# A change to a kernel

A Trainium2 kernel in raw Bass. Each change is traced through the code before it is run; then its result is given, and at the end why.

## The inputs

From the reference program:

~~~python
D_MODEL = 1024
BATCH = 1
SEQ = 256
DEPTH = 2
HEAD_DIM_ATTN = 64
N_HEADS_SB = 8
N_HEADS_DIL = 8
WIDTH_SB = N_HEADS_SB * HEAD_DIM_ATTN
WIDTH_DIL = N_HEADS_DIL * HEAD_DIM_ATTN
ATTN_WIDTH = WIDTH_SB + WIDTH_DIL
DIL_CONFIGS = ((128, 1), (512, 4), (2048, 16))
Q_BLOCK = 128
NUM_BUCKETS = 32
MAX_DISTANCE = 2048
N_HEADS_MLSTM = 8
HEAD_DIM_MLSTM = D_MODEL // N_HEADS_MLSTM
MLSTM_WIDTH = N_HEADS_MLSTM * HEAD_DIM_MLSTM
MLSTM_CHUNK = 128
CONV_WIDTH = 4
FORGET_BIAS_LO = 3.0
FORGET_BIAS_HI = 6.0
D_FF = 2816
N_EVEN = (DEPTH + 1) // 2
N_ODD = DEPTH // 2
EPS = 1e-6
N_EVEN_2 = (DEPTH + 1) // 2
N_ODD_2 = DEPTH // 2
HEAD_DIM = 64
NEG = -1e30
BIG = 1e30
NORM_EPS = 1e-6
N_BUCKETS = 32
MAX_DISTANCE_2 = 1024
N_BIAS_HEADS = 8
NSA_HEADS = 8
NSA_KV_HEADS = 2
NSA_GROUP = NSA_HEADS // NSA_KV_HEADS
CMP_LEN = 32
CMP_STRIDE = 16
CMP_HIDDEN = 256
SLC_BLOCK = 64
SLC_TOPN = 16
NSA_WINDOW = 512
NSA_QBLOCK = 128
MOBA_HEADS = 8
MOBA_BLOCK = 256
MOBA_TOPK = 3
MLA_HEADS = 4
def setup_inputs(seed=0):
    out = dict(first_inputs(seed))
    for name, value in second_inputs(seed + 1).items():
        if name != "x":
            out[name + "_2"] = value
    return out
def setup_inputs(seed=0):
    import zlib
    import numpy as np
    out = dict(_drawn_inputs(seed))
    spreads = {}
    factors = {'mlstm_head_g': 3.473,
     'rel_table_2': 3.129,
     'final_norm_2': 8.362,
     'norm_mix_2': 8.0,
     'norm_ffn_2': 3.498,
     'nsa_pos_k_2': 8.0,
     'nsa_pos_v_2': 8.0,
     'nsa_ck_w1_2': 4.53,
     'nsa_ck_w2_2': 5.074,
     'mla_q_norm_2': 8.0,
     'mla_kv_norm_2': 8.0,
     'mla_w_q_up_2': 3.111,
     'swa_sinks_2': 46.57}
    for name, (base, spread) in spreads.items():
        noise = np.random.default_rng([zlib.crc32(name.encode()), seed]).standard_normal(out[name].shape)
        drawn = base * np.exp(spread * noise) if base else spread * noise
        out[name] = jnp.asarray(drawn.astype(out[name].dtype))
    for name, factor in factors.items():
        out[name] = (out[name] * factor).astype(out[name].dtype)
    return out
~~~

## The kernel

This version passes the check below. Parts that the changes do not touch are left out, as marked.

~~~python
import math
from contextlib import ExitStack
import numpy as np
import concourse.bass as bass
from concourse import mybir
F32 = mybir.dt.float32
F32R = mybir.dt.float32r
ALU = mybir.AluOpType
ACT = mybir.ActivationFunctionType
AX = mybir.AxisListType
P = 128
T = 256
TT = T // P
D = 1024
# ... lines 15 to 28 left out
GAINBUFS = 4
# ... lines 30 to 41 left out
C_IDENT = 0
# ... lines 43 to 98 left out
def build(nc, I, out):
    ctx = ExitStack()
    with ctx:
# ... lines 102 to 112 left out
        nrm = sb("nrm", [P, TT, D])
# ... lines 114 to 116 left out
        gain = [sb(f"gain{i}", [P, D]) for i in range(GAINBUFS)]
# ... lines 118 to 135 left out
        stat = sb("stat", [P, 8])
        order = sb("group_order", [P, 4], mybir.dt.int32)
        psum = ctx.enter_context(nc.psum_tensor("psum", [P, 8, 512], F32))
# ... lines 139 to 159 left out
        dve_step = sem("dve_step")
        const_in = sem("const_in")
        x_in = sem("x_in")
        gain_in = [sem(f"gain{i}_in") for i in range(GAINBUFS)]
# ... lines 164 to 179 left out
        summed = sem("squares_summed")
# ... lines 181 to 191 left out
        x_added = sem("x_added")
        tile_done = sem("token_tile_done")
        scaled = sem("outputs_scaled")
        normed = sem("normed")
# ... lines 196 to 220 left out
        ident = const[:, C_IDENT:C_IDENT + P]
# ... lines 222 to 406 left out
        STAGES = []
# ... lines 408 to 460 left out
        for kind, _, more in stream:
# ... lines 462 to 483 left out
        def diagonal(s, t):
            g = sum(u for _, _, u in STAGES[:s])
            return gain[g % GAINBUFS][:, P * (t + 1):P * (t + 2)]
        def shifted_part(q):
            return nrm[:, q // 2, 512 * (q % 2):512 * (q % 2) + 512].rearrange("p (a b) -> p a b", a=4)
        def shifts_before(s):
            return sum(by_columns(j - 1) and STAGES[j - 1][1][0] is not None for j in range(1, s))
        def gate_after(s):
            return next(r for r in range(s, len(STAGES)) if STAGES[r][0] == "residual")
        COLUMNS = {sum(u for _, _, u in STAGES[:s]) for s in range(len(STAGES)) if by_columns(s)}
        ada_w = [big[:, SLOT * i:SLOT * (i + 1)].rearrange("p (k n) -> p k n", k=KT) for i in range(2)]
        ada_sum = [big[:, 2 * SLOT + D * i:2 * SLOT + D * (i + 1)] for i in range(2)]
        ada_bias = aux[0:1, 0:D]
        ADA_PIECES = {1: (0,), 2: (1, 2), 3: (3,), 4: (4, 5), 5: (6,), 6: (7, 8), 7: (9,), 8: (10, 11)}
        ADA_TURNS = {0: [(0, 0)], 1: [(0, 3)], 2: [(1, 0)], 3: [(1, 3)]}
        JOINED = [s > 0 and (name, STAGES[s - 1][0]) in (("norm", "residual"), ("final", "residual"),
                                                         ("turn", "norm"), ("ffn", "turn"), ("project", "turn"), ("moe", "router"), ("router", "turn"),
                                                         ("latent", "project"),
                                                         ("ffn", "setup"), ("outproj", "turn"),
                                                         ("residual", "ffn"), ("residual", "outproj"),
                                                         ("residual", "moe"))
                  for s, (name, _, _) in enumerate(STAGES)] + [False]
        CROSSED = [3 * (s - sum(JOINED[1:s + 1])) for s in range(len(STAGES) + 1)]
        def boundary(eng, s):
            if not JOINED[s]:
# ... lines 509 to 511 left out
        def ran(s, *names):
            return sum(n in names for n, _, _ in STAGES[:s])
        block = ctx.enter_context(nc.Block())
        @block.sync
        def _(sp):
# ... lines 517 to 533 left out
            for kind, what, more in stream:
                if kind == "one":
                    load(n, what, more)
                    n += 1
                elif kind == "ffn":
# ... lines 539 to 550 left out
        def _(pool):
            def load_gain(k):
                if k >= GAINBUFS:
                    pool.wait_ge(gain_used, k - GAINBUFS + 1)
                src = GAINS[k] if len(GAINS[k].shape) == 2 else GAINS[k].rearrange("(a n) -> a n", a=1)\
                    .broadcast_to([P, D])
                if k in COLUMNS:
                    pool.dma_start(gain[k % GAINBUFS][:, 0:KT], GAINS[k].rearrange("(k p) -> p k", p=P),
                                   allow_slow_non_contiguous=True)\
                        .then_inc(gain_in[k % GAINBUFS], 16)
                else:
                    pool.dma_start(gain[k % GAINBUFS][:, :], src).then_inc(gain_in[k % GAINBUFS], 16)
            def load_bias(kind):
                at = rowbuf[kind].offset + 127
# ... lines 565 to 619 left out
            for g in range(1, GAINBUFS):
                load_gain(g)
            g = GAINBUFS
            for s, (name, args, used) in enumerate(STAGES):
# ... lines 624 to 631 left out
                if name == "project" and args[0] != "attn":
                    pool.wait_ge(turn_low, 4 * ran(s, "turn"))
# ... lines 634 to 677 left out
        for name, args, _ in STAGES:
# ... lines 679 to 682 left out
            n_sq += 2 if name in ("norm", "final") or (name == "residual" and args[0] == "norm") else 0
        SPLIT0 = [PIECE0[s] - sum(raw_pieces(n, a) for n, a, _ in STAGES[:s])
                  for s in range(len(STAGES))]
        SPREAD0 = [sum(a[0] in ("ada", "gate") for n, a, _ in STAGES[:s] if n in ("norm", "residual"))
# ... lines 687 to 701 left out
        def early_after(s):
            return early(s + 4) if STAGES[s + 1][0] == "residual" else []
        def lows_ready(s):
            return 1 if s >= 4 and STAGES[s - 4][0] == "moe" else len(early(s))
        def wait_tile(eng, s, t):
            if t == 0:
                eng.wait_ge(tile_done, ran(s, "residual") + 1)
            elif STAGES[s - 1][0] == "moe":
                eng.wait_ge(returned, WINDOWS * ran(s, "moe"))
            else:
                eng.wait_ge(piece_used, PIECE0[s])
        NORMED = [sum(n == "residual" and a[0] == "norm" for n, a, _ in STAGES[:s]) for s in range(len(STAGES))]
        def k_gate(s):
            return sum(n == "residual" and a[0] == "gate" for n, a, _ in STAGES[:s])
# ... lines 716 to 719 left out
        def wait_gain(eng, g):
            eng.wait_ge(gain_in[g % GAINBUFS], 16 * (g // GAINBUFS + 1))
# ... lines 722 to 733 left out
        y_sum = [bias_cols[:, D * w:D * (w + 1)] if w < 3 else wide[:, :, :, :].rearrange("p a h w -> p (a h w)")
                 [:, 4096 + D * (w - 3):4096 + D * (w - 2)] for w in range(WINDOWS)]
        y_h, y_l = ([t[:, :, :].rearrange("p k t -> p (k t)")[:, D * i:D * (i + 1)] for i in range(2)] for t in (xh, xl))
# ... lines 737 to 770 left out
        def _(pe):
# ... lines 772 to 789 left out
            def x_half(s, half):
                pe.wait_ge(turn_low, 4 * (ran(s, "turn") - 1) + 3 + half)
            def setup(s, k):
                pe.wait_ge(extra_in, EXTRA["setup"])
                pe.transpose(psum[:, 0, 0:8], aux[0:8, 16:144], ident[0:8, 0:8])
# ... lines 795 to 797 left out
            def turn_pads():
                pe.wait_ge(setup_dve, 3)
                for i in range(2):
                    for t in range(TT):
                        lo, at = 383 - P * t, 32 * i + 8 * t
                        pe.transpose(psum[:, 4, at:at + 8], pad_m[i][:, lo + 1:lo + 1 + P], ident[0:8, 0:8])
                        last = pe.transpose(psum[:, 4, at + 16:at + 24], pad_b[i][:, lo:lo + P], ident[0:8, 0:8])
                last.then_inc(setup_pe, 1)
            def flip_pads():
                pe.wait_ge(setup_dve, 4)
                mm(psum[:, 5, 0:64], const[:, C_FLIP:C_FLIP + P], small[:, S_PAD:S_PAD + 64], True, True)\
                    .then_inc(setup_pe, 1)
# ... lines 810 to 817 stand in the diff
                        f = (4 * half + i) * P
                        if s and by_columns(s - 1):
                            last = mm(psum[:, q, i * P:(i + 1) * P], x[:, t, f:f + P],
                                      diagonal(s - 1, t), True, True)
                        else:
                            last = pe.transpose(psum[:, q, i * P:(i + 1) * P], nrm[:, t, f:f + P], ident)
                    last.then_inc(turned, 1)
                if s and by_columns(s - 1):
                    spread_vector(GAIN0[gate_after(s)], 6).then_inc(spread_pe, 1)
            def route_products(turn_, t):
                tokens = slice(t * P, (t + 1) * P)
                for kt in range(KT):
                    if kt % 4 == 0:
                        pe.wait_ge(turn_low, 4 * turn_ + 2 * t + kt // 4 + 1)
                    last = three(psum[0:E, 0, tokens], both((rw_high, rw_low), slice(0, P), slice(E * kt, E * kt + E)),
                                 both(xs, slice(0, P), kt, tokens), kt == 0, kt == KT - 1)
                return last
            def ffn(s, k, chunks):
# ... lines 836 to 838 left out
                def gate_up_products(c):
                    if c >= 2:
                        pe.wait_ge(hidden, h0 + steps * (c - 1))
                    for which, bank in (("g", GB + c % 2), ("u", UB + c % 2)):
# ... lines 843 to 845 left out
                        for f in range(2):
                            for kt in range(KT):
                                if c == 0 and which == "g" and f == 0 and kt % 4 == 0:
                                    x_half(s, kt // 4)
                                last = three(psum[:, bank, f * T:(f + 1) * T],
                                             both(w, slice(0, P), kt, slice(f * P, (f + 1) * P)),
                                             both(xs, slice(0, P), kt, slice(0, T)), kt == 0, kt == KT - 1)
                        last.then_inc(piece_used, 1)
                def down_products(c):
# ... lines 855 to 858 left out
                    def product(f, t, half):
                        return three(psum[:, 2 * t + half, :],
                                     both(h, slice(0, P), f, slice(t * P, (t + 1) * P)),
                                     both(w, slice(0, P), f, slice(half * 512, (half + 1) * 512)),
# ... lines 863 to 880 left out
            def project(s, k, name):
                widths = WIDTHS[name]
                for j, pieces in enumerate(PROJ[name]):
# ... lines 884 to 889 left out
                    for kind, c, m, _, _ in pieces:
                        rows, n_blocks = min(m, P), max(1, m // P)
                        for t in range(TT if kind in ("N", "V", "J") else n_blocks):
                            for kt in range(KT):
                                if j == 0 and kt % 4 == 0:
                                    x_half(s, kt // 4)
                                if kind in ("N", "V", "J"):
                                    rows, width, a, b = P, m, both(xs, slice(0, P), kt, slice(t * P, (t + 1) * P)), \
                                        both(w, slice(0, P), kt, slice(c, c + m))
                                else:
                                    width, b, a = T, both(xs, slice(0, P), kt, slice(0, T)), \
                                        both(w, slice(0, P), kt, slice(c + t * P, c + t * P + rows))
# ... lines 902 to 910 left out
            def turn_latents():
                pe.wait_ge(lat_dve, 1)
                for t in range(TT):
                    for i in range(2):
                        pe.transpose(psum[:, 4, i * T + t * P:i * T + (t + 1) * P],
                                     big_n(O_CQ, 256)[:, t, i * P:(i + 1) * P], ident)
                    last = pe.transpose(psum[:, 5, t * P:(t + 1) * P], big_n(O_CKV, P)[:, t, :], ident)
                last.then_inc(lat_pe, 1)
            def outproj(s, k):
                for j in range(4):
# ... lines 921 to 923 left out
                    for t in range(TT):
                        for kt in range(KT):
                            if j == 0 and kt % 4 == 0:
                                pe.wait_ge(turn_low, 4 * ran(s, "turn") - 4 + 2 * t + kt // 4 + 1)
                            last = three(psum[:, 2 * t + j // 2, (j % 2) * 256:(j % 2 + 1) * 256],
                                         both(xs, slice(0, P), kt, slice(t * P, (t + 1) * P)),
                                         both(w, slice(0, P), kt, slice(0, 256)), kt == 0, kt == KT - 1)
# ... lines 931 to 966 left out
            def soft_attention(s, k, names):
# ... lines 968 to 977 left out
                def turn_probs(name, p, side):
# ... lines 979 to 983 left out
                    for i in range(3):
                        last = pe.transpose(psum[:, 2 + side, i * P:(i + 1) * P],
                                            wide[:, 0, h, i * P:(i + 1) * P], ident)
                    last.then_inc(p_turned, 1)
                def values(name, p, side):
# ... lines 989 to 993 left out
                    pt, c = PT[side], slice(h * a["dv"], (h + 1) * a["dv"])
# ... lines 995 to 1018 left out
            def turn_gates():
                pe.wait_ge(extra_in, EXTRA["mlstm"])
                pe.transpose(psum[:, 4, 0:64], aux[0:64, 16:144], ident[0:64, 0:64]).then_inc(gates_pe, 1)
            def gate_columns():
                pe.wait_ge(gates_act, 2)
                for t in range(TT):
                    pe.transpose(psum[:, 7, 8 * t:8 * t + 8], aux[0:8, A_G + t * P:A_G + (t + 1) * P], ident[0:8, 0:8])
                    last = pe.transpose(psum[:, 7, 16 + 8 * t:24 + 8 * t],
                                        aux[0:8, A_F + t * P:A_F + (t + 1) * P], ident[0:8, 0:8])
                last.then_inc(gates_pe, 1)
            def mlstm(s, k):
                def products(h):
                    if h >= 2:
                        pe.wait_ge(ml_dve, 4 * (h - 1))
                    mm(psum[:, h % 2, 0:T], spread(ident[0:8, h], 1, P), aux[0:8, A_L:A_L + T], True, True)\
# ... lines 1034 to 1050 left out
            def spread_vector(g, bank):
                wait_gain(pe, g)
                for half in range(2):
                    last = mm(psum[:, bank + half, :], const[:, C_ONES:C_ONES + P],
                              gain[g % GAINBUFS][:, half * 512:(half + 1) * 512], True, True)
                return last
            def column_vector(g, at):
                wait_gain(pe, g)
                for f in range(KT):
                    last = mm(psum[:, 4, at + f:at + f + 1], gain[g % GAINBUFS][:, f * P:(f + 1) * P],
                              const[:, C_ONES:C_ONES + 1], True, True)
                return last
            def norm(s, k, m):
                if m is not None:
# ... lines 1065 to 1072 left out
            def residual(s, k, kind, coef):
                if k == 0:
                    turn_pads()
            def turn_positions():
                pe.wait_ge(extra_in, EXTRA["even"])
                pe.transpose(psum[:, 7, 0:32], aux[0:32, 0:P], ident[0:32, 0:32])
                pe.transpose(psum[:, 7, 32:64], aux[0:32, P:2 * P], ident[0:32, 0:32]).then_inc(comp_pe, 1)
# ... lines 1080 to 1089 left out
            def compressed(s, i):
                if i < 2:
                    hidden_blocks(s, 2 + i)
                if i == 3:
                    pe.wait_ge(comp_act, 1)
                    for part in range(4):
                        at = N_U + P * part
                        last = pe.transpose(psum[:, 7, part * 30:(part + 1) * 30], big[0:30, at:at + P],
                                            ident[0:30, 0:30])
# ... lines 1099 to 1119 left out
                if i == 7:
                    pe.wait_ge(cmp_act, 1)
                    for t in range(TT):
                        last = pe.transpose(psum[:, 7, t * P:(t + 1) * P], cS[:, t].rearrange("p h n -> p (h n)"), ident)
# ... lines 1124 to 1128 left out
            def latent(s, k):
# ... lines 1130 to 1158 left out
                for t in range(TT):
                    pe.transpose(psum[0:64, 2, t * P:(t + 1) * P], big_n(O_KR, 64)[:, t, :], ident)
                pe.wait_ge(lat_dve, 3)
                for h in range(MH):
                    for t in range(TT):
                        at = (h % 2) * T + t * P
                        last = pe.transpose(psum[0:64, 4 + h // 2, at:at + P], qm[:, t, h, P:P + 64], ident)
                last.then_inc(lat_pe, 1)
            def router(s, k):
                route_products(ran(s, "turn") - 1, 1).then_inc(route_pe, 1)
                pe.wait_ge(route_act, k + 1)
                for t in range(TT):
                    last = pe.transpose(psum[:, 1, E * t:E * t + E], route[0:E, R_AFF + t * P:R_AFF + (t + 1) * P],
                                        ident[0:E, 0:E])
# ... lines 1173 to 1184 left out
            def gather(k, part):
# ... lines 1186 to 1189 left out
                for j, bank in enumerate(banks):
# ... lines 1191 to 1194 left out
                    for i in range(per):
                        kt, w = per * j + i, width * P
                        for t in range(TT):
                            for rows in (rows_h, rows_l):
                                last = mm(psum[:, bank, i * w:(i + 1) * w], rows[:, t, kt * P:(kt + 1) * P],
                                          seats_of(t, first, width), t == 0 and rows is rows_h, t == TT - 1 and rows is rows_l)
# ... lines 1201 to 1208 left out
            def moe(s, k, layer):
                n0, b0, a0 = PIECE0[s], BLOCKS * k, (BLOCKS - 1) * k
                def gate_up(q):
                    for which, banks in (("g", GA), ("u", UA)):
                        for half in range(2):
# ... lines 1214 to 1219 left out
                            for w in windows_of(q):
# ... lines 1221 to 1233 left out
                                for i in range(KT // 2):
# ... lines 1235 to 1237 left out
                                    if w < 4:
                                        last = three(psum[:, banks[w == 1], :], window_x(w, kt),
                                                     both(piece, slice(0, P), i, slice(0, FE)), kt == 0, kt == KT - 1)
                                    else:
                                        for c in range(2):
                                            seats = slice(HALF * c, HALF * (c + 1))
# ... lines 1244 to 1247 left out
                def last_down():
# ... lines 1249 to 1252 left out
                    for part in range(2):
                        for f in range(4):
                            if part == 0:
                                piece_in(n + f // 2)
                            last = small_down(h, slot(n + f // 2, DN), f, slice(256 * part, 256 * (part + 1)), YA[0] + part)
# ... lines 1258 to 1267 left out
                def down(q):
                    for half in range(2):
# ... lines 1270 to 1275 left out
                        for w in windows_of(q):
# ... lines 1277 to 1281 left out
                            for i in range(2):
                                f = 2 * half + i
                                if w == 4:
                                    last = small_down(small_hidden, slot(n, DN), f, slice(0, 512), YA[0])
                                    continue
                                for side in range(2):
                                    last = three(psum[:, YA[w == 1] + side, :],
                                                 both(h, slice(0, P), slice(f * P, (f + 1) * P)),
                                                 both(piece, slice(0, P), i, slice(side * 512, (side + 1) * 512)),
                                                 f == 0, f == 3)
                        last.then_inc(piece_used, 1)
                def turn_hidden(q):
                    for w in windows_of(q):
                        pe.wait_ge(moe_hidden, b0 + block_of(q, w) + 1)
                        h = hT[w == 1][:, :, :].rearrange("p f t -> p (f t)")
                        for f in range(4 if w < 4 else 2):
                            last = pe.transpose(psum[:, UA[w == 1], f * P:(f + 1) * P], h[:, f * P:(f + 1) * P], ident)
                        last.then_inc(moe_turned, 1)
                def turn_slots():
# ... lines 1301 to 1303 left out
                    for w in range(WINDOWS):
                        for t in range(TT):
                            at = T * w + P * t
                            last = pe.transpose(psum[:, at // 512, at % 512:at % 512 + P],
                                                seats_of(t, w, 1).bitcast(F32), ident)
                    last.then_inc(slots_turned, 1)
                def give_back_last():
                    w = WINDOWS - 1
                    for part in range(2):
                        pe.wait_ge(half_low, 2 * k + part + 1)
                        at = slice(256 * part, 256 * (part + 1))
                        for t in range(TT):
                            for i, y in enumerate((y_h, y_l)):
                                for side in range(2):
                                    rows = slice(HALF * side, HALF * (side + 1))
# ... lines 1319 to 1355 left out
            fns = {"setup": setup, "turn": turn, "ffn": ffn, "moe": moe, "project": project, "outproj": outproj,
                   "stick": stick, "soft": soft_attention, "mlstm": mlstm, "norm": norm,
                   "residual": residual, "latent": latent, "router": router}
# ... lines 1359 to 1364 left out
        def _(act):
# ... lines 1366 to 1387 left out
            def norm(s, k, m):
                if s == 0:
                    act.wait_ge(x_in, 16)
                for t in range(TT):
                    if JOINED[s]:
                        act.wait_ge(x_added, 2 * ran(s, "residual") - 2 + t + 1)
                    link(act.activation(sq[:, :], x[:, t, :], ACT.Square, accum_out=stat[:, t:t + 1]))
                    root_mean(stat[:, t:t + 1], D).then_inc(squared, 1)
            def turn_columns(s, k):
                g = GAIN0[s - 1]
                cols_ = gain[g % GAINBUFS]
                wait_gain(act, g)
                for q in range(4):
                    tokens = slice((q // 2) * P, (q // 2 + 1) * P)
                    if STAGES[s - 1][1][0] is None:
# ... lines 1403 to 1412 left out
                if by_columns(s - 1):
                    return turn_columns(s, k)
                for q in range(4):
                    f = 4 * (q % 2)
                    act.wait_ge(turned, 4 * k + q + 1)
                    act.activation(xh[:, f:f + 4, (q // 2) * P:(q // 2 + 1) * P],
                                   psum[:, q, :].rearrange("p (a b) -> p a b", a=4), ACT.Copy).then_inc(turn_high, 1)
                    if STAGES[s + 1][0] == "router" and q % 2:
                        token_rows(s, q // 2)
# ... lines 1422 to 1428 stand in the diff
                n0 = PIECE0[s]
                c0, h0 = ffn_bases(k)
                n = 3
                def high_of(which, c):
                    high_part(chunk_piece(n0, which, c, chunks), DN if which == "d" else GU)
                def silu_of_gate(c):
                    act.wait_ge(piece_used, chunk_piece(n0, "g", c, chunks) + 1)
                    if c >= 2:
                        act.wait_ge(hidden, h0 + n * (c - 1))
# ... lines 1438 to 1460 left out
            def moe(s, k, layer):
# ... lines 1462 to 1523 left out
                for side in range(2):
                    at = slice(256 * side, 256 * side + 256)
                    act.wait_ge(half_added, 2 * k + side + 1)
                    act.activation(y_h[0][:, at], y_sum[WINDOWS - 1][:, at], ACT.Copy).then_inc(half_high, 1)
            def project(s, k, name):
# ... lines 1529 to 1532 left out
                for j, pieces in enumerate(PROJ[name]):
# ... lines 1534 to 1537 left out
                    for kind, c, m, dst, scale in pieces:
                        if kind == "N":
                            src = psum[:, b, at:at + TT * m].rearrange("p (t w) -> p t w", t=TT)
                            at += TT * m
                        elif kind == "J":
# ... lines 1543 to 1548 left out
                        elif kind == "V":
                            src = psum[:, b, 0:512].rearrange("p (t h w) -> p t h w", t=TT, h=2)
                        elif kind == "TT":
                            src = psum[:, b, 0:512]
                        elif kind == "T":
                            src = psum[0:m, b, at:at + T]
                            at += T
                        elif kind == "Z":
# ... lines 1557 to 1567 left out
                        if scale is None:
# ... lines 1569 to 1576 left out
            def latent_roots():
                act.wait_ge(proj_read, PROJ_AT["odd"] + 2)
                for t in range(TT):
                    act.activation(nrm[:, t, 0:256], big_n(O_CQ, 256)[:, t, :], ACT.Square,
                                   accum_out=stat[:, t:t + 1])
                    last = act.activation(nrm[:, t, 256:384], big_n(O_CKV, P)[:, t, :], ACT.Square,
                                          accum_out=stat[:, 2 + t:3 + t])
                link(last)
                root_mean(stat[:, 0:2], 256)
                root_mean(stat[:, 2:4], P).then_inc(lat_act, 1)
# ... lines 1587 to 1605 left out
            def residual(s, k, kind, coef):
                if kind == "norm":
                    for t in range(TT):
                        wait_tile(act, s, t)
                        act.activation(sq[:, :], psum[:, 2 * t:2 * t + 2, :].rearrange("p b w -> p (b w)"),
                                       ACT.Square, accum_out=stat[:, t:t + 1]).then_inc(summed, 1)
                        act.wait_ge(summed, 2 * NORMED[s] + t + 1)
                        root_mean(stat[:, t:t + 1], D, halved=coef == 0.5).then_inc(squared, 1)
            def copy_gate(s):
                act.wait_ge(spread_pe, SPREAD0[s] + 1)
                act.activation(gain[GAIN0[s] % GAINBUFS][:, :], psum[:, 6:8, :].rearrange("p b w -> p (b w)"),
                               ACT.Copy).then_inc(gate_copied, 1)
            def stick(s, k):
# ... lines 1619 to 1630 left out
                for t in range(TT):
                    act.activation(nrm[:, t, 0:512], psum[:, 4 + t, :], ACT.Copy)
            def soft_attention(s, k, names):
                run = pairs_of(names)
                for i, (name, p) in enumerate(run):
# ... lines 1636 to 1654 left out
                    if p == a["pairs"] - 1 and a["pad"] is not None:
# ... lines 1656 to 1660 left out
            def mlstm(s, k):
# ... lines 1662 to 1678 left out
                act.activation(stat[:, 7:8], const[:, C_EPS:C_EPS + 1], ACT.Sqrt)
# ... lines 1680 to 1691 left out
            def router(s, k):
                act.wait_ge(route_pe, 3 * k + 1)
                act.activation(route[0:E, R_AFF:R_AFF + T], psum[0:E, 0, 0:T], ACT.Sigmoid).then_inc(route_act, 1)
                link(act.activation(stat[:, 7:8], const[:, C_EPS:C_EPS + 1], ACT.Silu))
                copy_gate(gate_after(s))
            def final(s, k):
                norm(s, k, None)
            ones = const[:, C_ONES:C_ONES + 1]
            fns = {"setup": setup, "norm": norm, "turn": turn, "ffn": ffn, "moe": moe, "project": project,
                   "outproj": outproj, "residual": residual, "stick": stick, "soft": soft_attention,
                   "mlstm": mlstm, "latent": latent, "router": router, "final": final}
            act.wait_ge(const_in, 16)
            for s, (name, args, _) in enumerate(STAGES):
                if name in fns:
                    fns[name](s, INSTANCE[s], *args)
                if name in ("ffn", "moe", "outproj"):
                    act.activation(stat[:, 7:8], const[:, C_EPS:C_EPS + 1], ACT.Sqrt)
                boundary(act, s + 1)
            act.dma_start(out.rearrange("(t p) d -> p t d", p=P), nrm[:, :, :]).then_inc(out_done, 16)
            act.wait_ge(out_done, 16)
        @block.vector
        def _(dve):
# ... lines 1714 to 1718 left out
            def mark(ins, signal, value):
                ins.then_inc(signal, 1)
                dve.wait_ge(signal, value)
            def tt(out_, a, b, op):
                return dve.tensor_tensor(out_, a, b, op)
# ... lines 1724 to 1753 left out
            def copy_pads():
                dve.wait_ge(setup_pe, 2)
                mark(dve.tensor_copy(small[:, S_PAD:S_PAD + 64], psum[:, 4, 0:64]), setup_dve, 4)
# ... lines 1757 to 1762 left out
            def norm_columns(s, k, m):
                g = GAIN0[s]
                cols_ = gain[g % GAINBUFS]
                wait_gain(dve, g)
                if m is not None:
                    dve.wait_ge(spread_pe, SPREAD0[s] + 1)
                    dve.scalar_tensor_tensor(out=cols_[:, KT:2 * KT], in0=psum[:, 4, 0:KT], scalar=1.0,
                                             in1=cols_[:, 0:KT], op0=ALU.add, op1=ALU.mult)
                    link(dve.tensor_copy(cols_[:, 2 * KT:3 * KT], psum[:, 4, KT:2 * KT]))
# ... lines 1772 to 1779 stand in the diff
                g = GAIN0[s - 1]
                cols_ = gain[g % GAINBUFS]
                if STAGES[s - 1][1][0] is None:
                    for q in range(4):
                        tokens = slice((q // 2) * P, (q // 2 + 1) * P)
                        dve.wait_ge(turn_high, 4 * k + q + 1)
                        for i in range(4):
                            f = 4 * (q % 2) + i
                            ins = dve.scalar_tensor_tensor(out=xl[:, f, tokens], in0=psum[:, q, i * P:(i + 1) * P],
# ... lines 1789 to 1792 left out
                else:
                    def low_of(q):
                        f, tokens = 4 * (q % 2), slice((q // 2) * P, (q // 2 + 1) * P)
# ... lines 1796 to 1809 left out
                dve.wait_ge(turn_low, 4 * k + 4)
                for _ in range(STAGES[s - 1][2]):
                    dve.nop().then_inc(gain_used, 1)
            def norm(s, k, m):
                if by_columns(s):
                    return norm_columns(s, k, m)
                g = GAIN0[s]
                wait_gain(dve, g)
                scale, shift = (psum[:, b:b + 2, :].rearrange("p b w -> p (b w)") for b in (4, 6))
                if m is not None:
# ... lines 1820 to 1843 stand in the diff
                    place_pads()
            def turn(s, k):
                if by_columns(s - 1):
                    return turn_columns(s, k)
                if STAGES[s + 1][0] == "outproj" and early(s + 1):
                    low_part(s + 1, PIECE0[s + 1], GU)
                for q in range(4):
                    f = 4 * (q % 2)
                    place = (slice(0, P), slice(f, f + 4), slice((q // 2) * P, (q // 2 + 1) * P))
# ... lines 1853 to 1902 left out
            def moe(s, k, layer):
# ... lines 1904 to 1909 left out
                def gather_rests(part):
                    (hi, lo), _, width, banks, per = gather_parts(part)
                    for j, bank in enumerate(banks):
                        dve.wait_ge(gather_high, gather_count(k, part, j))
                        to = slice(per * j, per * (j + 1))
# ... lines 1915 to 1938 left out
                def add_outputs(q):
                    dve.wait_ge(piece_used, n0 + moe_index("d", q, 1) + 1)
                    for w in windows_of(q):
                        b = YA[w == 1]
                        n = D if w < 4 else D // 2
# ... lines 1944 to 1954 left out
                mark(dve.tensor_copy(weight, psum[:, 5, 16:16 + 4 * WINDOWS]), slot_weights_out, k + 1)
# ... lines 1956 to 1978 left out
                for side in range(2):
                    at = slice(256 * side, 256 * side + 256)
# ... lines 1981 to 1986 left out
                    ins = tt(y_l[0][:, at], total[:, at], y_h[0][:, at].bitcast(F32), ALU.subtract)
                    ins.then_inc(half_low, 1)
            def residual(s, k, kind, coef):
                g = GAIN0[s]
                factor = gain[g % GAINBUFS][:, :]
                if kind == "norm":
                    wait_gain(dve, g)
                else:
                    dve.wait_ge(gate_copied, k_gate(s) + 1)
# ... lines 1996 to 2006 stand in the diff
                        link(ins)
                    if kind == "norm":
                        dve.wait_ge(squared, SQ0[s] + t + 1)
                        link(dve.reciprocal(stat[:, t:t + 1], stat[:, t:t + 1]))
                        ins = dve.scalar_tensor_tensor(out=x[:, t, :], in0=nrm[:, t, :], scalar=stat[:, t:t + 1],
                                                       in1=x[:, t, :], op0=ALU.mult, op1=ALU.add)
                    else:
                        ins = tt(x[:, t, :], x[:, t, :], nrm[:, t, :], ALU.add)
                    ins.then_inc(x_added, 1)
# ... lines 2016 to 2033 left out
            def biased_scores(name, p):
# ... lines 2035 to 2039 left out
                hs = slice(ha, hb + 1, hb - ha)
# ... lines 2041 to 2052 left out
                if a["pad"] is not None:
# ... lines 2054 to 2060 left out
            def scaled_values(name):
# ... lines 2062 to 2066 left out
                if a["pad"] is not None:
# ... lines 2068 to 2072 left out
                if a["gate"] is not None:
                    link(tt(inv, inv, gate_of(a["gate"]), ALU.mult))
                dve.wait_ge(headout, 2 * pairs)
                for t in range(TT):
                    y = psum[:, 4 + t, :].rearrange("p (h w) -> p h w", h=heads)
                    o = nrm[:, t, a["dst"]:a["dst"] + 512].rearrange("p (h w) -> p h w", h=heads)
# ... lines 2079 to 2110 left out
            def gates(j):
                I_, F_, L_, B_, G_ = (aux[0:8, at:at + T] for at in (A_I, A_F, A_L, A_B, A_G))
                if j == 4:
                    dve.wait_ge(gates_pe, 1)
                    mark(dve.tensor_copy(small[:, S_CONVW:S_CONVW + 64], psum[:, 4, 0:64]), gates_dve, 1)
                    dve.wait_ge(proj_read, PROJ_AT["mlstm"] + 1)
                    mark(dve.tensor_scalar(F_, F_, aux[0:8, 1:2], None, ALU.add), gates_dve, 2)
# ... lines 2118 to 2120 left out
                if j == 5:
                    dve.wait_ge(gates_act, 1)
                    mark(dve.tensor_scalar(F_, F_, 0.0, None, ALU.min), gates_dve, 3)
                    mark(tt(F_, F_, L_, ALU.subtract), gates_dve, 4)
                    mark(dve.tensor_tensor_scan(B_, const[0:8, C_ONES:C_ONES + 1].to_broadcast([8, T]), F_, 0.0,
                                                ALU.mult, ALU.add), gates_dve, 5)
                    mark(dve.scalar_tensor_tensor(out=G_, in0=I_, scalar=aux[0:8, 0:1], in1=B_, op0=ALU.add,
                                                  op1=ALU.subtract), gates_dve, 6)
                    mark(dve.tensor_tensor_scan(L_, G_, G_, 0.0, ALU.max, ALU.max), gates_dve, 7)
                    mark(tt(F_, B_, L_, ALU.add), gates_dve, 8)
# ... lines 2131 to 2135 left out
            def convolve(c):
                dve.wait_ge(proj_read, PROJ_AT["mlstm"] + c + 1)
                for step, tap in enumerate((1, 2, 3, 0)):
                    for i, acc in enumerate(conv_sum):
# ... lines 2140 to 2145 left out
                        elif tap:
                            ins = dve.scalar_tensor_tensor(out=acc[:, tap:T], in0=src[:, 0:T - tap], scalar=w,
                                                           in1=acc[:, tap:T], op0=ALU.mult, op1=ALU.add)
                        else:
                            ins = dve.scalar_tensor_tensor(out=src, in0=src, scalar=w, in1=acc, op0=ALU.mult,
                                                           op1=ALU.add)
                        ins.then_inc(gates_dve, 1)
            def mlstm(s, k):
                scale = 1.0 / math.sqrt(P)
                g = GAIN0[s]
                def output_gates():
                    wait_gain(dve, g)
                    for t in range(TT):
                        ins = tt(oM[:, t, :], oM[:, t, :], gain[g % GAINBUFS][:, :], ALU.mult)
                    mark(ins, gain_used, g + 1)
                def gated_outputs(group):
                    hs = slice(4 * group, 4 * group + 4)
# ... lines 2163 to 2166 left out
                for h in range(H):
# ... lines 2168 to 2180 left out
                    mark(tt(e, e, const[:, C_MINCL:C_MINCL + W3], ALU.mult), ml_dve, 4 * h + 3)
# ... lines 2182 to 2196 left out
                for t in range(TT):
                    tt(nrm[:, t, :].rearrange("p (h w) -> p h w", h=H), raw[:, t, :, 0:P], spread(den[:, t, :], 2, P),
                       ALU.mult)
            def positions():
                dve.wait_ge(comp_pe, 1)
                mark(dve.tensor_copy(big[:, N_POS:N_POS + 64], psum[:, 7, 0:64]), comp_dve, 1)
# ... lines 2203 to 2213 left out
            def compressed(i):
# ... lines 2215 to 2222 left out
                if i == 4:
                    dve.wait_ge(comp_pe, 3)
                    for v in range(2):
                        rows, at = slice(64 * v, 64 * v + 64), N_KCMP + 16 * v
# ... lines 2227 to 2229 left out
                if i == 5:
                    dve.wait_ge(cmp_pe, 1)
                    ps = psum[:, 7, 0:256].rearrange("p (g t v n) -> p g t v n", g=4, t=TT, v=2)
                    for v in range(2):
                        heads = slice(4 * v, 4 * v + 4)
# ... lines 2235 to 2250 left out
                if i in (8, 9):
                    t = i - 8
                    part = wide_flat[:, 3072 + 512 * t:3584 + 512 * t].rearrange("p (h w) -> p h w", h=H)
                    o = nrm[:, t, 0:512].rearrange("p (h w) -> p h w", h=H)
                    dve.wait_ge(cmp_pe, 3 + t)
                    ins = tt(part, psum[:, 7, :].rearrange("p (h w) -> p h w", h=H), spread(inv[:, t, :], 2, 64), ALU.mult)
                    mark(ins, cmp_dve, 3 + t)
# ... lines 2258 to 2274 left out
            def latent_columns_turned():
                dve.wait_ge(lat_act, 1)
                link(dve.reciprocal(stat[:, 0:4], stat[:, 0:4]))
                dve.wait_ge(extra_in, EXTRA["odd"])
                for t in range(TT):
                    cq, ckv = big_n(O_CQ, 256)[:, t, :], big_n(O_CKV, P)[:, t, :]
                    dve.scalar_tensor_tensor(out=cq, in0=cq, scalar=stat[:, t:t + 1], in1=aux[:, 0:256],
                                             op0=ALU.mult, op1=ALU.mult)
                    ins = dve.scalar_tensor_tensor(out=ckv, in0=ckv, scalar=stat[:, 2 + t:3 + t], in1=aux[:, 256:384],
# ... lines 2284 to 2306 left out
            def router(s, k):
# ... lines 2308 to 2319 left out
                for t in range(TT):
                    dve.wait_ge(rows_high, 2 * k + t + 1)
                    tt(rows_l[:, t, :].rearrange("p (k q) -> p k q", k=KT),
                       nrm[:, t, :].rearrange("p (q k) -> p k q", k=KT),
# ... lines 2324 to 2384 left out
            def final(s, k):
# ... lines 2386 to 2407 left out
    I = {name: nc.dram_tensor(f"in_{name}", a.shape, F32, kind="ExternalInput").ap() for name, a in arrays.items()}
# ... lines 2409 to 2412 left out
~~~

## The check

Each version is built for the chip and then run in the instruction-level simulator with its race detector on. The run must end, and the outputs must be finite and agree with the reference within bounds. A version can fail by a data race, a semaphore race, a deadlock, NaN or inf, wrong values, a read of memory that it has not written, or a refusal by the build. The simulator fills memory that was never written with NaN and refuses most reads of bytes that still belong to an earlier tile.

## Change 1, to the kernel above

~~~diff
--- before.py
+++ after.py
@@ -810,8 +810,8 @@
             def turn(s, k):
                 for q in range(4):
                     t, half = q // 2, q % 2
-                    if JOINED[s] and half == 0:
-                        pe.wait_ge(normed, 2 * ran(s, "norm") - 2 + t + 1)
+                    if JOINED[s] and q != 1:
+                        pe.wait_ge(normed, 3 * ran(s, "norm") - 3 + max(q, 1))
                     if q == 2 and STAGES[s + 1][0] == "router":
                         route_products(k, 0)
                     for i in range(4):
@@ -1422,7 +1422,7 @@
             def token_rows(s, t):
                 if t == 1:
                     link(act.activation(stat[:, 7:8], const[:, C_EPS:C_EPS + 1], ACT.Sigmoid))
-                act.wait_ge(normed, 2 * ran(s, "norm") - 2 + t + 1)
+                act.wait_ge(normed, 3 * ran(s, "norm") - 3 + 2 * t + 1)
                 act.activation(rows_h[:, t, :].rearrange("p (k q) -> p k q", k=KT),
                                nrm[:, t, :].rearrange("p (q k) -> p k q", k=KT), ACT.Copy).then_inc(rows_high, 1)
             def ffn(s, k, chunks):
@@ -1772,8 +1772,8 @@
                 for t in range(TT):
                     dve.wait_ge(squared, SQ0[s] + t + 1)
                     link(dve.reciprocal(stat[:, t:t + 1], stat[:, t:t + 1]))
-                    mark(dve.tensor_scalar(diagonal(s, t), ident, stat[:, t:t + 1], None, ALU.mult),
-                         normed, 2 * ran(s, "norm", "final") + t + 1)
+                    dve.tensor_scalar(diagonal(s, t), ident, stat[:, t:t + 1], None, ALU.mult).then_inc(normed, t + 1)
+                    dve.wait_ge(normed, 3 * ran(s, "norm", "final") + 2 * t + 1)
                 if k == 1:
                     place_pads()
             def turn_columns(s, k):
@@ -1820,24 +1820,21 @@
                     weight = gain[g % GAINBUFS][:, :]
                     dve.wait_ge(spread_pe, SPREAD0[s] + 1)
                     link(dve.scalar_tensor_tensor(out=weight, in0=scale, scalar=1.0, in1=weight, op0=ALU.add, op1=ALU.mult))
+                done = 3 * ran(s, "norm", "final")
                 for t in range(TT):
-                    if m is None:
-                        if JOINED[s]:
-                            dve.wait_ge(x_added, 2 * ran(s, "residual") - 2 + t + 1)
-                        tt(nrm[:, t, :], x[:, t, :], gain[g % GAINBUFS][:, :], ALU.mult)
                     dve.wait_ge(squared, SQ0[s] + t + 1)
                     link(dve.reciprocal(stat[:, t:t + 1], stat[:, t:t + 1]))
-                    if m is None:
-                        ins = dve.tensor_scalar(nrm[:, t, :], nrm[:, t, :], stat[:, t:t + 1], None, ALU.mult)
-                    else:
-                        ins = dve.scalar_tensor_tensor(out=nrm[:, t, :], in0=x[:, t, :], scalar=stat[:, t:t + 1],
-                                                       in1=gain[g % GAINBUFS][:, :], op0=ALU.mult, op1=ALU.mult)
-                    done = 2 * (ran(s, "norm", "final")) + t + 1
-                    if m is None:
-                        mark(ins, normed, done)
-                    else:
+                    halves = [slice(0, D)] if t == 0 else [slice(0, 512), slice(512, D)]
+                    for part in halves:
+                        ins = dve.scalar_tensor_tensor(out=nrm[:, t, part], in0=x[:, t, part], scalar=stat[:, t:t + 1],
+                                                       in1=gain[g % GAINBUFS][:, part], op0=ALU.mult, op1=ALU.mult)
+                        if m is None:
+                            ins.then_inc(normed, 1)
+                    if m is not None:
                         link(ins)
-                        mark(tt(nrm[:, t, :], nrm[:, t, :], shift, ALU.add), normed, done)
+                        for part in halves:
+                            tt(nrm[:, t, part], nrm[:, t, part], shift[:, part], ALU.add).then_inc(normed, 1)
+                    dve.wait_ge(normed, done + 2 * t + 1)
                 for _ in range(1 if m is None else 3):
                     dve.nop().then_inc(gain_used, 1)
                 if k == 1:
@@ -1996,11 +1993,7 @@
                 for t in range(TT):
                     y = psum[:, 2 * t:2 * t + 2, :].rearrange("p b w -> p (b w)")
                     wait_tile(dve, s, t)
-                    if kind == "norm":
-                        dve.wait_ge(summed, 2 * NORMED[s] + t + 1)
-                        ins = tt(nrm[:, t, :], y, factor, ALU.mult)
-                    else:
-                        ins = tt(nrm[:, t, :], y, factor, ALU.mult)
+                    ins = tt(nrm[:, t, :], y, factor, ALU.mult)
                     if t == TT - 1:
                         mark(ins, gain_used, g + 1)
                     else:
~~~

### Trace

1. The diff, hunk by hunk.
- PE `turn`: waits on `normed` at q = 0, 2, 3 with base `3 * ran(s, "norm") - 3`, in place of waits at q = 0, 2 with base 2n − 2.
- ACT `token_rows`: the wait on `normed` becomes base + `2 * t + 1`.
- DVE `norm_columns`: the diagonal write increments `normed` by `t + 1`, then waits for `3 * ran(...) + 2 * t + 1`.
- DVE `norm`: the two-step path for `m is None` becomes one `scalar_tensor_tensor`; tile 1 is split into two 512-column halves of `nrm`, `x`, `gain`, `shift`; three increments of `normed` per stage; the `x_added` wait is removed.
- DVE `residual`: the wait `dve.wait_ge(summed, 2 * NORMED[s] + t + 1)` before the read of PSUM banks 2t, 2t+1 is removed.

2. Increments of `normed` in `norm`. With n earlier norm stages, `done = 3n`. At t = 0 one part adds 1, giving 3n+1, and the wait is `done + 1`. At t = 1 two parts add 1 each, giving 3n+2 and 3n+3, and the wait is `done + 3`. For `m is not None` the increments sit on the `shift` adds, with the same totals. First norm: 1, 2, 3. Second: 4, 5, 6. Each wait equals a value the stage reaches.

3. Increments in `norm_columns`. t = 0 adds 1 (3n+1, wait 3n+1); t = 1 adds 2 (3n+3, wait `2*1+1` = 3n+3). The stage total is 3, matching step 2, so mixed sequences of the two forms keep the base 3n.

4. PE `turn`. At the turn after norm number n, `ran(s, "norm")` = n+1, so the base is 3n. q = 0 waits 3n+1 and reads `nrm[:, 0, 0:512]`; q = 1 reads `nrm[:, 0, 512:1024]`, covered by the same wait since tile 0 is written whole. q = 2 waits 3n+2 and reads `f` = 0..511 of tile 1, the first half; q = 3 waits 3n+3 for columns 512..1023. Can 3n+2 be met by the wrong increment? Both come from VectorE, whose queue is strict FIFO per the Trainium skill, page "PSUM — Partial Sum Buffer", so the first half supplies it. For a by-columns norm, q = 2 needs `diagonal(s - 1, 1)`; the counter jumps from 3n+1 to 3n+3 on that write alone, so `wait_ge` at 3n+2 passes only after it. The wait value 3n+2 is never held exactly in that case; only one increment can carry the counter past it, so no ambiguity of source arises. PE counts `"norm"` and DVE counts `"norm", "final"`; `final` is the last stage, so the counts agree.

5. ACT `token_rows`. t = 0 waits 3n+1 and reads all of `nrm[:, 0, :]`; t = 1 waits 3n+3 and reads all of tile 1, both halves done. DVE's `final` (lines 2386 to 2407) is left out; whether it counts `normed` at two per stage cannot be read from the printed lines.

6. The removed `x_added` wait in `norm`. The new instruction reads `x[:, t, part]`, written by the residual's last instruction on DVE, which increments `x_added`. Is that read still ordered? ACT's `norm` has `act.wait_ge(x_added, 2 * ran(s, "residual") - 2 + t + 1)`, then the Square and `root_mean(...).then_inc(squared, 1)`. DVE waits `dve.wait_ge(squared, SQ0[s] + t + 1)` before the read, so the order passes through ACT. For s = 0 the chain runs through `act.wait_ge(x_in, 16)`. `stat[:, t:t + 1]` is guarded by `link(dve.reciprocal(...))`.

7. The split with `m is not None`. `link(ins)` holds only the second half; the first half precedes it on the same FIFO queue, so both are done before the `shift` adds read `nrm`. `shift[:, part]` is a slice of banks 6 and 7 flattened to 1024 columns: 0:512 is bank 6, 512:1024 is bank 7. It is the only PSUM input of its instruction, which is legal. All SBUF inputs start at partition 0. The `gain_used` nops follow the wait on `normed` at `done + 3`, so the gain buffer has been read by then. The arithmetic x·stat·gain only changes the order of two fp32 products.

8. The removed wait in `residual`, for `kind == "norm"`. ACT does `wait_tile(act, s, t)` and then `act.activation(sq[:, :], psum[:, 2 * t:2 * t + 2, :]..., ACT.Square, accum_out=...).then_inc(summed, 1)`. DVE does `wait_tile(dve, s, t)` and then `tt(nrm[:, t, :], y, factor, ALU.mult)` with `y = psum[:, 2 * t:2 * t + 2, :]`. Both read banks 0 and 1 at t = 0 and banks 2 and 3 at t = 1, on all 128 partitions.

9. Does anything else order these two reads? At t = 0, DVE's earlier waits are `wait_gain(dve, g)`, a DMA semaphore, and `tile_done` at `ran(s, "residual") + 1`. ACT waits on the same semaphore at the same value. A residual after `ffn`, `outproj` or `moe` is JOINED, so `boundary` puts no barrier there, and a barrier would precede both reads in any case. The wait on `squared` comes after the multiply, so it does not guard it. At t = 1, DVE has passed `squared` at `SQ0[s] + 1`, which orders it behind ACT's t = 0 Square only; ACT's t = 1 Square of banks 2 and 3 and DVE's multiply are both released by `piece_used` at `PIECE0[s]`. No semaphore joins them at either trip. The removed wait, at `2 * NORMED[s] + t + 1`, was exactly the value ACT's Square posts.

10. Is read against read a fault? The Trainium skill, page "PSUM — Partial Sum Buffer", states that two engines on one bank and quadrant at once raise a collision error, ScalarE reads against VectorE reads included, and that colliding readers mostly get wrong data. ScalarE's Square and VectorE's multiply, each over 1024 columns, start from the same signal and overlap on the same banks. This is a PSUM bank conflict between unordered accesses.

11. Does a residual of kind `"norm"` occur? The `STAGES` list is left out. The printed `NORMED`, the `n_sq` term for `args[0] == "norm"` and the semaphore `summed` all serve that kind, and both engines carry a branch for it. For `kind == "gate"` ACT's `residual` reads no PSUM tile and the multiply is unchanged.

12. Weighing. The new `normed` counting closes in every printed wait (steps 2 to 5), and the dropped `x_added` wait is replaced by the chain through `squared`. The one fault shown is the lost ordering of steps 8 to 10: it is structural, present on every schedule, and met at the first residual of kind `"norm"`, t = 0, banks 0 and 1. The unseen `final` comes later than that. The forecast is a failure by a data race in the form of a PSUM bank conflict between ACT and DVE.

Verdict before the run: it fails with a data race (chance of passing: 25 in 100).

### Result

The version failed with a data race.

~~~text
PsumBankConflict: PSUM bank conflict (core 0): Activation READ(psum) and the earlier DVE READ(psum) both use PSUM bank 0, partitions 0-31, and nothing orders them: the earlier instruction is DVE instruction #97 and engine Activation is only synchronized with DVE instructions through #94.
Prior Instruction I-18059 : DVE TensorTensor wait:S[token_tile_done]>=1 out=[dt.float32@nrm_set:[[2048, 128], [1, 1024]]] in=[dt.float32@psum_set:[[4096, 128], [1, 1024]], dt.float32@gain1_set:[[1024, 128], [1, 1024]]] op=AluOpType.mult  update:S[dve_step]++1
Current Instruction I-15528 : ACT Activation wait:S[token_tile_done]>=1 out=[dt.float32@squares_64_set:[[1024, 128], [1, 1024]], dt.float32@stat_set:[[8, 128], [1, 1]]] in=[dt.float32@psum_set:[[4096, 128], [1, 1024]], 0, 1, 0] func=ActivationFunctionType.Square  update:S[squares_summed]++1
~~~

## Trying a fix

Steps 8 to 10 found this fault. Current I-15528 is ACT's Square; prior I-18059 is DVE #97, the multiply by `gain1`. Both wait only for `token_tile_done` at 1 and read bank 0; ACT is synchronized with DVE through #94. The removed `summed` wait must return for both tiles.

~~~diff
--- before.py
+++ after.py
@@ -1994,4 +1994,6 @@
                     y = psum[:, 2 * t:2 * t + 2, :].rearrange("p b w -> p (b w)")
                     wait_tile(dve, s, t)
+                    if kind == "norm":
+                        dve.wait_ge(summed, 2 * NORMED[s] + t + 1)
                     ins = tt(nrm[:, t, :], y, factor, ALU.mult)
                     if t == TT - 1:
~~~

The Square posts `summed` on completion, at `2 * NORMED[s] + t + 1`, so the multiply now follows it for both tiles. ACT posts without waiting for that multiply, so no cycle arises. The three `normed` increments, the halves and the single multiply stay. The risk left is that a count of `normed` in the unprinted `final`, or another left-out reader, still uses base two; the printed counts close, so a pass is likely. Chance of passing: 88 in 100.

The patched version passed the check.

The run confirms that the restored `summed` wait clears the conflict and that no second fault shows in the simulator; the patched version was not run on a chip. The patch cures the fault. It gives up the overlap of the Square with the multiply for kind `"norm"`, and keeps the rest of the change. The forecast's doubt about `final` rested on left-out lines; the pass reveals no fault there. No single hunk was tested alone.

## Why change 1 failed

The rule that decides the case is in the Trainium skill, page "PSUM — Partial Sum Buffer": two engines may not use one bank and quadrant at once, even when both only read. Before the change, the `summed` wait kept the two reads apart at both values of t.

A chip would be harmed too wherever the two reads overlap in time (not run): the same page reports a collision error, status 1004, and mostly wrong data for readers that overlap.

The trace in hindsight. Steps 8 to 10 decided it, and their conclusion holds. The clause of step 9 on `piece_used` does not extend to a residual after a `moe` stage, where `wait_tile` at t = 1 waits on `returned`; that residual is of kind `"gate"`, for which ACT's `residual` reads no PSUM tile, so the conclusion stands. Step 11 inferred a residual of kind `"norm"` with `STAGES` left out; the message confirms it, and the wait for `token_tile_done` at 1 places it at the first residual, t = 0. Step 5 left the unseen DVE `final` open, and steps 6 and 7 leaned on the left-out `link` and `root_mean`. The patched version keeps the new `normed` counting, the jump by 2 of step 4 and the dropped `x_added` wait, so the simulator accepts those together; that settles nothing about the chip. The conflict at t = 1 in step 9 was not shown by a run of its own.

To carry over. When a change removes a wait in front of a PSUM read, check whether another engine reads or writes the same bank and quadrant and whether anything else orders the two accesses. Reads by ScalarE and VectorE of one bank and quadrant need an order, by one semaphore or by a chain of waits, although neither writes the bank.
